# A change to a kernel

A Trainium2 kernel in raw Bass. Each change is traced through the code before it is run; then its result is given, and at the end why.

## The inputs

From the reference program:

~~~python
D_MODEL = 1024
BATCH = 1
SEQ = 512
DEPTH = 2
EPS = 1e-6
D_FF = -(-8 * D_MODEL // (3 * 256)) * 256
POOL_WINDOWS = (2, 4, 8, 16)
POOL_WIDTH = D_MODEL // 2
POOL_GROUP = POOL_WIDTH // len(POOL_WINDOWS)
HGRN_HEADS = 4
HGRN_DK = 128
HGRN_DV = (D_MODEL // 2) // HGRN_HEADS
HGRN_CHUNK = 64
HGRN_KW = HGRN_HEADS * HGRN_DK
HGRN_VW = HGRN_HEADS * HGRN_DV
HYB_IN = POOL_WIDTH + 2 * HGRN_KW + 2 * HGRN_VW
HYB_OUT = POOL_WIDTH + HGRN_VW
DIL_GROUPS = ((128, 1), (512, 4), (2048, 16))
ATT_HEADS_PER_GROUP = 8
ATT_HEAD_DIM = 64
ATT_GROUP_WIDTH = ATT_HEADS_PER_GROUP * ATT_HEAD_DIM
N_ATT_HEADS = len(DIL_GROUPS) * ATT_HEADS_PER_GROUP
ATT_QKV = 3 * len(DIL_GROUPS) * ATT_GROUP_WIDTH
ATT_OUT = ATT_GROUP_WIDTH
REL_BUCKETS = 32
REL_MAX_DIST = 2048
N_HYB = (DEPTH + 1) // 2
N_ATT = DEPTH // 2
PLE_DIM = 256
Q_BLOCK = 128
RNN_WIDTH = 512
RNN_BLOCKS = 8
CONV_WIDTH = 4
LRU_C = 8.0
DSA_HEADS = 8
DSA_HEAD_DIM = 64
IDX_HEADS = 4
IDX_DIM = 64
DSA_TOPK_MAX = 256
def setup_inputs(seed=0):
    out = dict(first_inputs(seed))
    for name, value in second_inputs(seed + 1).items():
        if name != "x":
            out[name + "_2"] = value
    return out
def setup_inputs(seed=0):
    import zlib
    import numpy as np
    out = dict(_drawn_inputs(seed))
    spreads = {}
    factors = {'hy_conv_b_2': 7.761,
     'hy_ga_b_2': 8.0,
     'hy_gx_b_2': 8.0,
     'mla_q_norm_2': 8.0,
     'mla_kv_norm_2': 8.0}
    for name, (base, spread) in spreads.items():
        noise = np.random.default_rng([zlib.crc32(name.encode()), seed]).standard_normal(out[name].shape)
        drawn = base * np.exp(spread * noise) if base else spread * noise
        out[name] = __import__('jax').numpy.asarray(drawn.astype(out[name].dtype))
    for name, factor in factors.items():
        out[name] = (out[name] * factor).astype(out[name].dtype)
    return out
~~~

## The kernel

This version passes the check below. Parts that the changes do not touch are left out, as marked.

~~~python
from contextlib import ExitStack
import numpy as np
import concourse.bass as bass
from concourse import mybir
F32 = mybir.dt.float32
F32R = mybir.dt.float32r
ACT = mybir.ActivationFunctionType
ALU = mybir.AluOpType
AX_X = mybir.AxisListType.X
P = 128
T = 512
TT = T // P
D = 1024
DC = D // P
FF = 2816
FF_PARTS = (12, 10)
# ... lines 17 to 21 left out
ATT_SCALE = 0.125
DSA_H, IDX_H, TOPK = 8, 4, 128
# ... lines 24 to 28 left out
UNIT = 2048
BIAS_PITCH = 640
def unit_plan():
    plan = [("hyb_in", DC, 256)] * 10 + [("hyb_out", DC, 256)] * 4
    ffn = []
# ... lines 34 to 39 left out
    for _ in range(4):
# ... lines 41 to 45 left out
    for _ in range(4):
# ... lines 47 to 49 left out
PLAN = unit_plan()
VEC = {}
def _vec_columns():
    at = 0
# ... lines 54 to 60 left out
NVEC = _vec_columns()
CST = {}
def _cst_columns():
    at = 0
# ... lines 65 to 69 left out
NCST = _cst_columns()
def stop_units(stop):
    u = 0
    for k in range(1, stop + 1):
        last = {1: "hyb_out", 3: "att_out", 5: "hy_out", 6: "mlp_out", 7: "mla_out", 8: "mlp_out"}.get(k, "ffn_out")
        while PLAN[u][0] != last:
            u += 1
        first = {2: FF_PARTS, 4: FF_PARTS, 6: FF2_PARTS, 8: FF2_PARTS}.get(k)
# ... lines 78 to 84 left out
def runs(plan, first):
    out, u = [], first
    while u < len(plan):
        size, k = plan[u][1] * plan[u][2], u
        while k < len(plan) and plan[k][1] * plan[k][2] == size:
            k += 1
        out.append((u, k - u, size))
        u = k
    return out
# ... lines 94 to 100 left out
        self.j, self.qks, self.adds, self.vs, self.w, self.col, self.last = j, qks, adds, vs, w, col, last
# ... lines 102 to 104 left out
class Counts:
    def __init__(self):
        self.v = {}
    def up(self, sem, by=1):
        e, o = self.v.get(id(sem), (0, 0))
        self.v[id(sem)] = (e, o + by)
        return e + (o + by)
# ... lines 112 to 114 left out
    def loop(self, eng, rounds, per):
        return Loop(self, eng, rounds, per)
class Loop:
    def __init__(self, counts, eng, rounds, per):
        self.c, self.eng, self.rounds, self.per = counts, eng, rounds, per
# ... lines 120 to 136 left out
def program(nc, a, out, stop):
    with ExitStack() as ctx:
        base = [(nc.sbuf_base + 63) // 64 * 64]
        def sb(name, shape, dt=F32, at=None):
            size = int(np.prod(shape[1:])) * 4
# ... lines 142 to 157 left out
        vecs = sb("vecs", [P, NVEC])
        cst = sb("cst", [P, NCST])
        mods = sb("mods", [P, 4, 24])
        small = sb("small", [P, 48])
        sq = sb("sq", [P, 2, T])
        tmp = sb("tmp", [P, 2, T])
        rstd = sb("rstd", [P, T])
        acc_first, acc = (q.rearrange("p (a n) -> p a n", a=2) for q in (tmp[:, 0, :], rstd[:, :]))
        assert base[0] <= nc.sbuf_usable_end, (base[0], nc.sbuf_usable_end)
        silu_c = small[:, 0:8]
        eps_rms, eps_ln = small[:, 8:9], small[:, 9:10]
        one_t = small[:, 10:11]
        spl = small[:, 12:16]
        decay = small[:, 16:20]
# ... lines 172 to 174 left out
        def vec(name, i=0, n=1):
            at, _ = VEC[name]
            return vecs[:, at + i:at + i + n]
        def con(name, i=0, n=None):
# ... lines 179 to 184 stand in the diff
            return hhi[:, c, :], hlo[:, c, :]
        zq = sb("zq", [P, 4, T], F32, sc0)
        zg = sb("zg", [P, 4, T], F32, sc0 + 8192)
# ... lines 188 to 226 left out
        pin = sb("pin", [P, 2, T], F32, sc1)
        adw_a = [sb(f"adw_a{i}", [P, UNIT], F32, (sc0, sc0 + 8192, sc1, sc1 + 8192, sc1 + 16384, sc1 + 24576)[i])
                 for i in range(6)]
# ... lines 230 to 235 stand in the diff
        s.x_in = ctx.enter_context(nc.semaphore("x_in"))
        s.raw0 = ctx.enter_context(nc.semaphore("raw0"))
        s.raw1 = ctx.enter_context(nc.semaphore("raw1"))
        s.whi_ok = ctx.enter_context(nc.semaphore("whi_ok"))
        s.wlo_ok = ctx.enter_context(nc.semaphore("wlo_ok"))
        s.ready = ctx.enter_context(nc.semaphore("ready"))
        s.mm = ctx.enter_context(nc.semaphore("mm"))
        s.ev_a = ctx.enter_context(nc.semaphore("ev_a"))
        s.ev_d = ctx.enter_context(nc.semaphore("ev_d"))
        s.silu_ok = ctx.enter_context(nc.semaphore("silu_ok"))
# ... lines 246 to 249 left out
        s.h_ok = ctx.enter_context(nc.semaphore("h_ok"))
        s.y_ok = ctx.enter_context(nc.semaphore("y_ok"))
        s.sa_ok = ctx.enter_context(nc.semaphore("sa_ok"))
        s.x_ok = ctx.enter_context(nc.semaphore("x_ok"))
        s.dv = ctx.enter_context(nc.semaphore("dv"))
# ... lines 255 to 284 left out
        s.ada_acc = ctx.enter_context(nc.semaphore("ada_acc"))
        s.nb_ok = ctx.enter_context(nc.semaphore("nb_ok"))
# ... lines 287 to 292 stand in the diff
        scratch = nc.dram_tensor("bias_rows", (3, 8, P, BIAS_PITCH), F32, kind="Internal")
        def heads_pair(hp):
            steps = []
            for j in range(TT):
                for hh in range(2):
# ... lines 298 to 301 left out
                    for g, k0, k1 in seg:
# ... lines 303 to 310 left out
        def sparse_steps():
            steps = []
            for j in range(TT):
                w, moff = P * (j + 1), P * (0, 0, 2, 5)[j]
                for h in range(DSA_H):
                    rows, i = slice(64 * (h % 2), 64 * (h % 2) + 64), len(steps)
                    mask = con("causal") if j == 0 else msk[:, moff:moff + w]
                    steps.append(Step(
                        j=j, qks=[(LB[i % 2], w, [(qk[rows, 4 + h // 2, j * P:(j + 1) * P], qk[rows, 3, 0:w])])],
                        adds=[(LB[i % 2], 0, w, bh[:, 0:w], None)], vs=[vi[:, b, 0:64] for b in range(j + 1)], w=w,
                        col=64 * h, last=h == DSA_H - 1, lag=2, scale=ATT_SCALE, nout=4, chunk=4,
# ... lines 322 to 335 left out
        plan = PLAN[:stop_units(stop)]
        offs = [0]
        for _, kc, nc_ in PLAN:
            offs.append(offs[-1] + P * kc * nc_)
        def ada_unit(k):
            return a["ada"][bass.ds(k * (P * UNIT), P * UNIT)].rearrange("(p n) -> p n", p=P)
        @block.sync
        def _(sp):
# ... lines 344 to 373 stand in the diff
        @block.gpsimd
        def _(pool):
# ... lines 376 to 380 left out
            nc.gpsimd.memset(small[:, 11:12], 0.0).then_inc(s.ready, 1)
            def low(slot, size):
                pool.wait_ge(s.whi_ok, n.up(s.whi_ok))
                nc.gpsimd.tensor_tensor(wlo[:, slot, 0:size], raw[:, slot, 0:size],
                                        whi[:, slot, 0:size].bitcast(F32), ALU.subtract).then_inc(s.wlo_ok, 1)
            for u0, count, size in runs(plan, 0):
                pairs = count // 2 if count >= 4 else 0
                if pairs:
                    with n.loop(pool, pairs, {s.whi_ok: 2}):
                        for j in range(2):
                            low((u0 + j) % 2, size)
                for u in range(u0 + 2 * pairs, u0 + count):
                    low(u % 2, size)
        @block.tensor
        def _(pe):
            n = Counts()
            st = State()
            def switch(ev):
                if st.ev is not None and st.ev is not ev:
                    pe.wait_ge(st.ev, n.at(st.ev) + 4)
                st.ev = ev
# ... lines 402 to 407 left out
            def fm_unit(slot, tile0, kc, tiles, xs, chunks=None, after=None, wid=None):
                pe.wait_ge(s.wlo_ok, n.up(s.wlo_ok))
# ... lines 410 to 434 left out
            def lin(units, xs, chunks=None, after=None):
                _, kc, w = plan[st.u]
                first = None if chunks is None else (chunks, n.at(chunks))
                for j in range(units):
                    fm_unit(st.u % 2, st.tile, kc, w // P, xs, first if j == 0 else None,
                            None if after is None else (lambda t, j=j: after(j * (w // P) + t)))
                    st.u += 1
                    st.tile += w // P
                if chunks is not None:
                    n.up(chunks, kc)
            def lin_loop(units, xs, chunks=None, after=None):
                _, kc, w = plan[st.u]
                step = 4 * P // w
                assert units % step == 0 and step % 2 == 0
                first = None if chunks is None else (chunks, n.at(chunks))
                moved = {s.wlo_ok: step, st.ev: 4}
                if after is not None:
                    moved[s.ada_acc] = 2
                with n.loop(pe, units // step, moved) as i:
                    for j in range(step):
                        fm_unit((st.u + j) % 2, st.tile + j * (w // P), kc, w // P, xs, first if j == 0 else None,
                                None if after is None else (lambda t, j=j: after(i, j * (w // P) + t)))
                st.u += units
                st.tile += units * (w // P)
                if chunks is not None:
                    n.up(chunks, kc)
            def feature_sum(k, last=DC - 1, dst=None):
                pe.wait_ge(s.sq_ok, n.up(s.sq_ok))
                pe.matmul(B4[:, :], ones, sq[:, k % 2, :], start=(k == 0), stop=(k == last)).then_inc(s.ss_mm, 1)
            def norm_sums():
                for c in range(DC):
                    feature_sum(c)
            def sums_after(t):
                if t >= 1:
# ... lines 469 to 487 stand in the diff
                    pe.matmul((B4, B5)[g % 2][:, :], vec("poolw", g * P, P), zw[:, g % 2, :], start=True, stop=True)\
                        .then_inc(s.pe_to_dve, 1)
                for h in range(HGRN_H):
                    for l in range(len(LEVELS) + 1):
                        pe.wait_ge(s.dve_to_pe, n.up(s.dve_to_pe))
                        q_, k_ = (zqe[:, l % 2, :], zke[:, l % 2, :]) if l < len(LEVELS) else (zq[:, h, :], zk[:, h, :])
                        for t in range(TT):
                            tk = slice(t * P, (t + 1) * P)
                            mm = pe.matmul((B4, B5)[l % 2][:, tk], k_[:, tk], q_[:, tk], start=True, stop=True)
# ... lines 497 to 516 left out
                    pe.matmul(B4[:, :], ones, sq[:, 0, :], start=True, stop=True).then_inc(s.pe_to_act, 1)
# ... lines 518 to 585 left out
            def layer_sums(t):
                for k in ([t - 1] if t else []) + ([t] if t == DC - 1 else []):
                    pe.wait_ge(s.sq_ok, n.up(s.sq_ok))
                    pe.matmul(B5[:, :], ones, m[:, k, :], start=(k == 0), stop=(k == DC - 1))
                    pe.matmul(B4[:, :], ones, sq[:, k % 2, :], start=(k == 0), stop=(k == DC - 1)).then_inc(s.ss_mm, 1)
            def sparse_mixer():
                switch(s.ev_a)
                lin(2, hin, s.h_ok)
                pe.wait_ge(s.wlo_ok, n.up(s.wlo_ok))
# ... lines 595 to 618 left out
            def mla_mixer():
# ... lines 620 to 626 left out
                pe.matmul(B6[:, :], con("perm"), krr, start=True, stop=True).then_inc(s.pe_to_dve, 1)
                hb = n.at(s.h_ok)
                for g in range(4):
                    fm_unit(st.u % 2, st.tile, 4, 3, hin, (s.h_ok, hb))
                    st.u, st.tile = st.u + 1, st.tile + 3
                    if g == 0:
                        pe.wait_ge(s.h_ok, hb + 6)
# ... lines 634 to 640 left out
                    pe.matmul(B6[:, :], con("perm"), qrr, start=True, stop=True).then_inc(s.pe_to_dve, 1)
# ... lines 642 to 645 left out
            def mlp():
# ... lines 647 to 650 left out
                for part in range(2):
                    switch(s.ev_a)
                    lin_loop(8, hin)
                    switch(s.ev_d)
                    if part == 0:
                        lin_loop(8, hidden, s.y_ok)
                    else:
                        lin(8, hidden, s.y_ok, layer_sums)
            def ffn(sums=None):
                switch(s.ev_d)
# ... lines 661 to 682 stand in the diff
                dilated_mixer()
            if stop > 3:
                norm_sums()
                ffn()
# ... lines 687 to 695 left out
        def _(act):
            n = Counts()
            st = State()
            def split(slot, size):
                act.wait_ge(s_raw[slot], n.up(s_raw[slot], 16))
                act.activation(whi[:, slot, 0:size], raw[:, slot, 0:size], ACT.Copy).then_inc(s.whi_ok, 1)
# ... lines 702 to 707 left out
            def read(units, per, func, dst, width=T, after=None):
                t0 = tile[0]
                for j in range(units):
                    for t in range(per):
                        k = j * per + t
                        act.wait_ge(s.mm, n.up(s.mm))
                        if t == per - 1:
                            split_next()
                        act.activation(dst(k), LB[(t0 + k) % 4][:, 0:width], func).then_inc(s.ev_a, 1)
                        n.up(s.ev_a)
                        if after is not None:
                            after(k)
                tile[0] += units * per
# ... lines 721 to 728 left out
            def root(scale, eps):
                act.activation(rstd[:, :], B4[:, :], ACT.Sqrt, bias=eps, scale=scale).then_inc(s.rms_ok, 1)
# ... lines 731 to 737 left out
            def out_tiles(units, per, src=None):
                t0 = tile[0]
                for k in range(DC):
# ... lines 741 to 746 left out
                    act.activation(sq[:, k % 2, :], b[:, :], ACT.Square).then_inc(s.sq_ok, 1)
                    act.activation(m[:, k, :], b[:, :], ACT.Copy).then_inc(s.ev_a, 1)
# ... lines 749 to 775 stand in the diff
                act.wait_ge(s.ev_d, n.up(s.ev_d, 2))
# ... lines 777 to 787 stand in the diff
                    if h >= 2:
                        act.wait_ge(s.dve_to_act, n.up(s.dve_to_act))
                    act.activation(tmp[:, h % 2, :], zk[:, h, :], ACT.Abs).then_inc(s.av, 1)
                    act.wait_ge(s.av, n.up(s.av))
                    act.activation(tmp[:, h % 2, :], tmp[:, h % 2, :], ACT.Exp, scale=-1.0).then_inc(s.av, 1)
                    act.wait_ge(s.av, n.up(s.av))
                    act.activation(tmp[:, h % 2, :], tmp[:, h % 2, :], ACT.Ln, bias=one_t).then_inc(s.act_to_dve, 1)
# ... lines 795 to 800 left out
                for h in range(HGRN_H):
# ... lines 802 to 808 left out
                    act.activation(sq[:, 0, :], B6[:, :], ACT.Square).then_inc(s.act_to_pe, 1)
                    act.wait_ge(s.pe_to_act, n.up(s.pe_to_act))
# ... lines 811 to 827 stand in the diff
                    act.wait_ge(s.ev_d, n.up(s.ev_d) + 4)
                    if k >= 2:
                        act.wait_ge(s.ss_mm, n.up(s.ss_mm))
                    act.activation(sq[:, k % 2, :], m[:, k, :], ACT.Square).then_inc(s.sq_ok, 1)
                act.wait_ge(s.ss_mm, n.up(s.ss_mm, 2))
                tile[0] += DC
                root(1.0 / D, eps_rms)
# ... lines 835 to 921 left out
            def sparse_mixer():
# ... lines 923 to 938 left out
                for t in range(4):
                    act.wait_ge(s.pe_to_act, n.up(s.pe_to_act))
                    act.activation(rg[:, 1, :], B4[:, :], ACT.Sigmoid, bias=vec("ga_b", t)).then_inc(s.av, 1)
                    act.activation(rg[:, 2, :], B5[:, :], ACT.Sigmoid, bias=vec("gx_b", t)).then_inc(s.act_to_dve, 1)
# ... lines 943 to 955 left out
            def mla_mixer():
# ... lines 957 to 965 left out
                act.activation(rstd[:, :], B4[:, :], ACT.Sqrt, bias=eps_rms, scale=1.0 / 512).then_inc(s.rms_ok, 1)
                act.activation(sq[:, 0, :], B5[:, :], ACT.Sqrt, bias=eps_rms, scale=1.0 / 256).then_inc(s.rms_ok, 1)
# ... lines 968 to 987 left out
            def mlp(i):
# ... lines 989 to 995 left out
                for part in range(2):
                    t0 = tile[0]
                    rounds = 3
                    def relu_unit(t0, j, last):
                        for t in range(2):
# ... lines 1001 to 1006 left out
                            act.activation(tmp[:, t, :], LB[(t0 + 2 * j + t) % 4][:, :], ACT.Relu).then_inc(s.ev_a, 1)
# ... lines 1008 to 1011 left out
                    st.u += 2 * rounds
# ... lines 1013 to 1015 left out
                    if part == 0:
                        for _ in range(8):
                            act.wait_ge(s.mm, n.up(s.mm))
                            split_next()
# ... lines 1020 to 1036 stand in the diff
                write_bias()
                dilated_mixer()
            if stop > 3:
                pre_norm(3)
                ffn()
# ... lines 1042 to 1050 left out
        def _(v):
            n = Counts()
            tile = [0]
            def chain(ins):
                ins.then_inc(s.dv, 1)
                v.wait_ge(s.dv, n.up(s.dv))
# ... lines 1057 to 1064 left out
            def pre_norm(ls):
                recip()
                for c in range(DC):
                    if c >= 2:
                        v.wait_ge(s.h_ok, n.at(s.h_ok))
# ... lines 1070 to 1074 left out
            def low_part(c, shift):
                v.wait_ge(s.hi_ok, n.up(s.hi_ok))
                v.scalar_tensor_tensor(hlo[:, c, :], tmp[:, c % 2, :], shift, hhi[:, c, :].bitcast(F32),
                                       ALU.add, ALU.subtract).then_inc(s.h_ok, 1)
# ... lines 1079 to 1087 left out
            def ada_products(slot, landed, k, acc=acc):
                v.wait_ge(landed, n.up(landed, 16))
                v.wait_ge(s.ada_mm, n.up(s.ada_mm))
                b = acc[:, k % 2, :]
                chain(v.tensor_scalar(b, slot[:, 0:256], silu_c[:, 0:1], None, ALU.mult))
                for c in range(1, DC):
                    ins = v.scalar_tensor_tensor(b, slot[:, c * 256:c * 256 + 256], silu_c[:, c:c + 1], b,
                                                 ALU.mult, ALU.add)
# ... lines 1096 to 1111 stand in the diff
                tile[0] += k
# ... lines 1113 to 1121 stand in the diff
                    b = tmp[:, h % 2, :]
# ... lines 1123 to 1128 stand in the diff
                    src, k, w = zu[:, g, :], 1, 0
                    bufs = (tmp[:, 0, :], tmp[:, 1, :])
                    while k < win:
# ... lines 1132 to 1134 left out
                        chain(v.tensor_tensor(dst[:, k:T], src[:, k:T], src[:, 0:T - k], ALU.add))
# ... lines 1136 to 1142 left out
                    v.tensor_tensor(d[:, 0:16], src[:, 0:16], con("inv", 16 * g, 16), ALU.mult).then_inc(s.dv, 1)
# ... lines 1144 to 1147 left out
                for g in range(2, 4):
                    v.wait_ge(s.pe_to_dve, n.up(s.pe_to_dve))
                    v.wait_ge(s.y_ok, n.at(s.y_ok))
# ... lines 1151 to 1153 left out
                for h in range(HGRN_H):
                    v.wait_ge(s.y_ok, n.at(s.y_ok))
# ... lines 1156 to 1173 left out
                    def collect(l, done=s.dv):
# ... lines 1175 to 1179 left out
                        else:
                            chain(v.tensor_tensor(zt[:, :, :], ps, mask, ALU.mult))
                            v.tensor_tensor(za[:, :, :], za[:, :, :], zt[:, :, :], ALU.add).then_inc(done, 1)
# ... lines 1183 to 1210 left out
                    chain(v.scalar_tensor_tensor(zs[:, 1, :], zs[:, 0, :], decay[:, 1:2], B7[:, P:2 * P],
                                                 ALU.mult, ALU.add))
                    v.scalar_tensor_tensor(zs[:, 2, :], zs[:, 1, :], decay[:, 2:3], B7[:, 2 * P:3 * P],
                                           ALU.mult, ALU.add).then_inc(s.dve_to_pe, 1)
                    n.up(s.dve_to_pe)
                    v.wait_ge(s.act_to_dve, n.up(s.act_to_dve))
                    chain(v.reciprocal(rstd[:, :], rstd[:, :]))
                    chain(v.tensor_tensor(tmp[:, 0, :], B6[:, :], rstd[:, :], ALU.mult))
                    chain(v.scalar_tensor_tensor(tmp[:, 0, :], tmp[:, 0, :], vec("out_norm"), zg[:, h, :],
# ... lines 1220 to 1225 stand in the diff
                moved = {s.mm: 4, s.sa_ok: 2, s.dv: 2, s.ev_d: 4}
                if ada:
# ... lines 1228 to 1235 stand in the diff
                            .then_inc(s.ev_d, 2)
                        v.wait_ge(s.ev_d, n.up(s.ev_d, 2) + 4)
# ... lines 1238 to 1254 stand in the diff
                        .then_inc(s.ev_d, 1)
                    n.up(s.ev_d)
                tile[0] += DC
                post_norm(ls)
# ... lines 1259 to 1264 left out
            def attention(steps):
                for i in range(len(steps) + 3):
                    if i < len(steps):
                        q = steps[i]
                        if q.slope is not None:
                            v.scalar_tensor_tensor(bh[:, 0:q.w], q.slope[1], q.slope[0], q.slope[2],
                                                   ALU.mult, ALU.add).then_inc(s.dv, 1)
                            v.wait_ge(s.dv, n.up(s.dv))
                        v.wait_ge(s.sc_mm, n.up(s.sc_mm))
                        for k, (bank, at, w, add, _) in enumerate(q.adds):
# ... lines 1275 to 1279 left out
                            else:
                                v.scalar_tensor_tensor(q.S[:, i % 2, at:at + w], src, q.scale, add,
                                                       ALU.mult, ALU.add).then_inc(done, 1)
# ... lines 1283 to 1318 left out
                v.wait_ge(s.y_ok, n.at(s.y_ok))
# ... lines 1320 to 1372 left out
            def sparse_mixer():
# ... lines 1374 to 1399 left out
                for t in range(4):
# ... lines 1401 to 1403 left out
                    for k in range(3):
                        d = 3 - k
                        ins = v.scalar_tensor_tensor(xc[:, d:T], xr[:, t, 0:T - d], cw(k), xc[:, d:T],
# ... lines 1407 to 1429 left out
                    v.wait_ge(s.y_ok, n.at(s.y_ok))
# ... lines 1431 to 1435 left out
            def rotate(first, src):
# ... lines 1437 to 1439 left out
                for h in range(4):
                    r = slice(32 * h, 32 * h + 32)
                    ins = v.tensor_tensor(qk[64:96, first + h, :], tmp[r, 0, :], tmp[r, 1, :], ALU.add)
                    if h < 3:
                        chain(ins)
                ins.then_inc(s.dve_to_pe, 1)
                v.wait_ge(s.dve_to_pe, n.up(s.dve_to_pe))
            def mla_mixer():
# ... lines 1448 to 1456 left out
                v.wait_ge(s.h_ok, n.at(s.h_ok))
# ... lines 1458 to 1464 left out
            def mlp(i):
# ... lines 1466 to 1470 left out
                for k in range(8):
                    v.wait_ge(s.mm, n.up(s.mm))
                    v.tensor_tensor(m[:, k, :], m[:, k, :], LB[(tile[0] + k) % 4][:, :], ALU.mult)\
                        .then_inc(s.ev_d, 1)
                    n.up(s.ev_d)
                tile[0] += 8
                for part in range(2):
                    t0 = tile[0]
                    with n.loop(v, 4, {s.mm: 4, s.ev_a: 4, s.dv: 4, s.sa_free: 4}) as r:
                        for t in range(4):
# ... lines 1481 to 1487 left out
                            v.tensor_tensor(lo, sq[:, t % 2, :], hi.bitcast(F32), ALU.subtract).then_inc(s.y_ok, 1)
                    n.up(s.y_ok, 16)
                    tile[0] += 16
                    if part == 0:
                        for k in range(8):
                            v.wait_ge(s.mm, n.up(s.mm))
                            v.tensor_tensor(m[:, k, :], m[:, k, :], LB[(tile[0] + k) % 4][:, :], ALU.add)\
                                .then_inc(s.ev_d, 1)
                            n.up(s.ev_d)
                        tile[0] += 8
                add_tiles(False)
                layer_norm("ln2_g", "ln2_b", i, i == 0 and stop > 6)
# ... lines 1500 to 1512 stand in the diff
            if stop > 1:
                ffn(1, True)
# ... lines 1515 to 1517 left out
            if stop > 3:
                ffn(3)
# ... lines 1520 to 1529 left out
def weight_stream(v):
# ... lines 1531 to 1540 left out
    def ffn(l):
        wi, wo, c0 = v["ffn_w_in"][l], v["ffn_w_out"][l], 0
        for k in FF_PARTS:
            for c in range(c0, c0 + k):
                out.append(block_of(wi, full, span(c * P, P) + span(FF + c * P, P)))
            cols_in(wo, span(0, D), P, rows(c0, k))
            c0 += k
    def mlp(l):
        cols_in(v["ple_w_gate_2"][l], span(0, D))
        cols_in(v["ple_w_proj_2"][l], span(0, D), 512, rows(0, 2))
        c0 = 0
# ... lines 1552 to 1558 left out
        at = lambda kind, g: span(kind * 1536 + g * 512 + hp * P, P)
# ... lines 1560 to 1588 left out
def small_vectors(v):
    col = lambda q: np.asarray(q).reshape(-1, P).T
# ... lines 1591 to 1601 left out
def constants():
    p, f = np.arange(P)[:, None], np.arange(P)[None, :]
    level = []
# ... lines 1605 to 1614 left out
    for i in range(P):
        first = i % 32 < 16
# ... lines 1617 to 1656 left out
~~~

## The check

Each version is built for the chip and then run in the instruction-level simulator with its race detector on. The run must end, and the outputs must be finite and agree with the reference within bounds. A version can fail by a data race, a semaphore race, a deadlock, NaN or inf, wrong values, a read of memory that it has not written, or a refusal by the build. The simulator fills memory that was never written with NaN and refuses most reads of bytes that still belong to an earlier tile.

## Change 1, to the kernel above

~~~diff
--- before.py
+++ after.py
@@ -179,6 +179,7 @@
             at, size = CST[name]
             return cst[:, at + i:at + i + (n or size)]
         ident, ones = con("ident"), con("ones")
+        acc_ffn = con("level", 0, T).rearrange("p (a n) -> p a n", a=2)
         def hidden(c):
             return ghi[:, c, :], glo[:, c, :]
         def hin(c):
@@ -230,6 +231,7 @@
         adw_b = [sb(f"adw_b{i}", [P, UNIT], F32, (g0_at, g0_at + 8192, sc1 - 16384, sc1 - 8192)[i])
                  for i in range(4)]
         adw_c = [adw_a[1], adw_a[3]]
+        ada_first = adw_a + adw_b[0:2]
         s = Semaphores()
         s.vecs_in = ctx.enter_context(nc.semaphore("vecs_in"))
         s.cst_in = ctx.enter_context(nc.semaphore("cst_in"))
@@ -287,6 +289,9 @@
         s.hi_ok = ctx.enter_context(nc.semaphore("hi_ok"))
         ada_b_in = [ctx.enter_context(nc.semaphore(f"ada_b_in{i}")) for i in range(4)]
         ada_in = [ctx.enter_context(nc.semaphore(f"ada_in{i}")) for i in range(6)]
+        ada_first_in = ada_in + ada_b_in[0:2]
+        s.c_in = ctx.enter_context(nc.semaphore("c_in"))
+        s.ones_in = ctx.enter_context(nc.semaphore("ones_in"))
         s_raw = (s.raw0, s.raw1)
         LB = [ctx.enter_context(nc.psum_tensor(f"lin{i}", [P, T], F32)) for i in range(4)]
         B4, B5, B6, B7 = (ctx.enter_context(nc.psum_tensor(f"bank{i}", [P, T], F32)) for i in range(4, 8))
@@ -344,30 +349,68 @@
             n = Counts()
             def load(dst, src, which):
                 sp.dma_start(dst, src).then_inc(which, 16)
-            load(vecs[:, :], a["vecs"], s.vecs_in)
-            load(cst[:, :], a["cst"], s.cst_in)
-            load(x[:, :, :], a["x"], s.x_in)
-            for j in range(6):
-                load(adw_a[j][:, :], ada_unit(j), ada_in[j])
             def unit(slot, off, size):
                 load(raw[:, slot, 0:size], a["w"][bass.ds(off, P * size)].rearrange("(p n) -> p n", p=P), s_raw[slot])
-            for u in range(2):
-                unit(u, offs[u], plan[u][1] * plan[u][2])
-            for j in range(6, 12):
+            load(vecs[:, 0:8], a["vecs"][:, 0:8], s.c_in)
+            load(cst[:, 0:2 * P], a["cst"][:, 0:2 * P], s.ones_in)
+            for k in range(4):
+                load(ada_first[k][:, :], ada_unit(k), ada_first_in[k])
+            load(x[:, :, :], a["x"], s.x_in)
+            for k in range(4, 6):
+                load(ada_first[k][:, :], ada_unit(k), ada_first_in[k])
+            unit(0, offs[0], UNIT)
+            load(vecs[:, 8:NVEC], a["vecs"][:, 8:NVEC], s.vecs_in)
+            for k in range(6, 8):
+                load(ada_first[k][:, :], ada_unit(k), ada_first_in[k])
+            unit(1, offs[1], UNIT)
+            load(cst[:, 2 * P:NCST], a["cst"][:, 2 * P:NCST], s.cst_in)
+            for k in range(8, 10):
+                load(adw_b[k - 6][:, :], ada_unit(k), ada_b_in[k - 6])
+            def next_unit(u, size):
+                sp.wait_ge(s.wlo_ok, n.up(s.wlo_ok))
+                unit(u % 2, offs[u], size)
+            n.up(s.ada_acc, 4)
+            def ring(k):
                 sp.wait_ge(s.ada_acc, n.up(s.ada_acc))
-                load(adw_a[j - 6][:, :], ada_unit(j), ada_in[j - 6])
-            for j in range(4):
-                load(adw_b[j][:, :], ada_unit(12 + j), ada_b_in[j])
-            for u0, count, size in runs(plan, 2):
-                pairs = count // 2 if count >= 4 else 0
-                if pairs:
-                    with n.loop(sp, pairs, {s.wlo_ok: 2}) as i:
-                        for j in range(2):
-                            sp.wait_ge(s.wlo_ok, n.up(s.wlo_ok))
-                            unit((u0 + j) % 2, i * (2 * P * size) + (offs[u0] + j * P * size), size)
-                for u in range(u0 + 2 * pairs, u0 + count):
-                    sp.wait_ge(s.wlo_ok, n.up(s.wlo_ok))
-                    unit(u % 2, offs[u], size)
+                load(adw_b[(k - 6) % 4][:, :], ada_unit(k), ada_b_in[(k - 6) % 4])
+            for u, ks in ((2, ()), (3, (10, 11, 12, 13)), (4, (14, 15, 16)), (5, (17, 18, 19)), (6, (20, 21)),
+                          (7, (22, 23)), (8, ()), (9, ()), (10, ()), (11, ())):
+                next_unit(u, UNIT)
+                for k in ks:
+                    ring(k)
+            sp.wait_ge(s.y_ok, 8)
+            for k in range(2):
+                load(adw_c[k][:, :], ada_unit(24 + k), ada_in[k])
+            for u in (12, 13, 14, 15):
+                next_unit(u, UNIT)
+            n.up(s.ada_acc, 4)
+            def ffn_units(u0, pairs, k0):
+                with n.loop(sp, pairs, {s.wlo_ok: 2, s.ada_acc: 2}) as i:
+                    for j in range(2):
+                        sp.wait_ge(s.ada_acc, n.up(s.ada_acc))
+                        load(adw_c[j][:, :], ada_unit(i * 2 + (k0 + j)), ada_in[j])
+                        sp.wait_ge(s.wlo_ok, n.up(s.wlo_ok))
+                        unit((u0 + j) % 2, i * (2 * P * UNIT) + (offs[u0] + j * P * UNIT), UNIT)
+            def plain_units(first, last):
+                for u0, count, size in runs(plan[:last], first):
+                    pairs = count // 2 if count >= 4 else 0
+                    if pairs:
+                        with n.loop(sp, pairs, {s.wlo_ok: 2}) as i:
+                            for j in range(2):
+                                sp.wait_ge(s.wlo_ok, n.up(s.wlo_ok))
+                                unit((u0 + j) % 2, i * (2 * P * size) + (offs[u0] + j * P * size), size)
+                    for u in range(u0 + 2 * pairs, u0 + count):
+                        next_unit(u, size)
+            ffn_units(16, 5, 26)
+            for k in range(2):
+                sp.wait_ge(s.ada_acc, n.up(s.ada_acc))
+                load(adw_c[k][:, :], ada_unit(36 + k), ada_in[k])
+            plain_units(26, 36)
+            ffn_units(36, 4, 38)
+            for k in range(2):
+                sp.wait_ge(s.ada_acc, n.up(s.ada_acc))
+                load(adw_c[k][:, :], ada_unit(46 + k), ada_in[k])
+            plain_units(44, len(plan))
             sp.wait_ge(s.x_ok, 8 * stop)
             sp.dma_start(out, x[:, :, :]).then_inc(s.out_ok, 16)
             sp.wait_ge(s.out_ok, 16)
@@ -469,19 +512,34 @@
                     feature_sum(t - 1)
                 if t == DC - 1:
                     feature_sum(t)
-            def ada_sum(k, col, acc=acc):
+            def ada_sum(slot, col, acc=acc):
                 pe.wait_ge(s.ada_acc, n.up(s.ada_acc))
                 for f in range(2):
-                    mm = pe.matmul(B5[:, bass.ds(col + f, 1)], acc[:, k % 2, f * P:f * P + P], ones[:, 0:1],
+                    mm = pe.matmul(B5[:, bass.ds(col + f, 1)], acc[:, slot, f * P:f * P + P], ones[:, 0:1],
                                    start=True, stop=True)
                 mm.then_inc(s.ada_mm, 1)
+            def ada_sums_first():
+                slot = 0
+                for k in range(8):
+                    if k in (2, 5):
+                        pe.wait_ge(ada_first_in[k], 16)
+                        for f in range(2):
+                            for c in range(DC):
+                                at = c * 256 + f * P
+                                pe.matmul(B5[:, 2 * k + f:2 * k + f + 1], ada_first[k][:, at:at + P],
+                                          silu_c[:, c:c + 1], start=(c == 0), stop=(c == DC - 1))
+                    else:
+                        ada_sum(slot % 2, 2 * k, acc_first)
+                        slot += 1
             def hgrn_mixer():
                 switch(s.ev_a)
-                lin(6, hin, s.h_ok, lambda t: ada_sum(t, 2 * t))
-                for _ in range(2):
+                lin(6, hin, s.h_ok, lambda t: t and ada_sum((t - 1) % 2, 16 + 2 * (t - 1)))
+                for half in range(2):
                     pe.wait_ge(s.wlo_ok, n.up(s.wlo_ok))
                     tok_unit(st.u % 2, st.tile, DC, 256, 0, 256, hin)
                     st.u, st.tile = st.u + 1, st.tile + 4
+                    for k in range(19 + 3 * half, 22 + 2 * half):
+                        ada_sum(k % 2, 2 * k)
                 lin(2, hin)
                 for g in range(4):
                     pe.wait_ge(s.dve_to_pe, n.up(s.dve_to_pe))
@@ -661,22 +719,23 @@
                 lin_loop(FF_PARTS[0], hin, s.h_ok, sums and sums(0))
                 switch(s.ev_a)
                 lin_loop(8, hidden, s.y_ok)
+                switch(s.ev_d)
+                lin_loop(FF_PARTS[1], hin, None, sums and sums(24))
                 if sums:
                     for k in range(2):
-                        ada_sum(k, 24 + 2 * k)
-                switch(s.ev_d)
-                lin_loop(FF_PARTS[1], hin, None, sums and sums(28))
+                        ada_sum(k, 44 + 2 * k, acc_ffn)
                 lin(8, hidden, s.y_ok, sums_after)
             pe.wait_ge(s.ready, 1)
+            pe.wait_ge(s.ones_in, 16)
+            pe.wait_ge(s.silu_ok, 1)
+            ada_sums_first()
+            norm_sums()
             pe.wait_ge(s.vecs_in, 16)
             pe.wait_ge(s.cst_in, 16)
-            for k in range(12):
-                ada_sum(k, 2 * k, acc_first)
-            norm_sums()
             hgrn_mixer()
             if stop > 1:
                 norm_sums()
-                ffn(lambda col: lambda i, t: None if t % 2 else ada_sum(t // 2, i * 4 + (col + t)))
+                ffn(lambda col: lambda i, t: ada_sum(t // 2, i * 4 + (col + t - 1), acc_ffn) if t % 2 else None)
             if stop > 2:
                 norm_sums()
                 bias_rows()
@@ -749,27 +808,17 @@
                     n.up(s.ev_a)
                 act.wait_ge(s.ss_mm, n.up(s.ss_mm, 2))
                 tile[0] += DC
-            def load_ada(j, k):
-                act.wait_ge(s.ada_acc, n.up(s.ada_acc))
-                act.dma_start(adw_c[j][:, :], ada_unit(k)).then_inc(ada_in[j], 16)
-            def swiglu_in(size, ada=None):
+            def swiglu_in(size):
                 t0 = tile[0]
                 rounds = size // 2 - 1
-                moved = {s.mm: 4, s.ev_d: 4, s_raw[0]: 16, s_raw[1]: 16}
-                if ada is not None:
-                    moved[s.ada_acc] = 2
-                with n.loop(act, rounds, moved) as i:
+                with n.loop(act, rounds, {s.mm: 4, s.ev_d: 4, s_raw[0]: 16, s_raw[1]: 16}):
                     for j in range(2):
                         silu_pair(t0, j)
                         split((st.u + j) % 2, UNIT)
-                        if ada is not None:
-                            load_ada(j, i * 2 + (ada + 2 + j))
                 st.u += 2 * rounds
                 for j in range(2):
                     silu_pair(t0, j)
                     split_next()
-                    if ada == 24:
-                        load_ada(j, 36 + j)
                 tile[0] += 2 * size
             def silu_pair(t0, j):
                 act.wait_ge(s.mm, n.up(s.mm))
@@ -777,11 +826,8 @@
                 act.activation(tmp[:, j, :], LB[(t0 + 2 * j) % 4][:, :], ACT.Silu).then_inc(s.sa_ok, 1)
                 act.wait_ge(s.mm, n.up(s.mm))
             def hgrn_mixer():
-                def load_ada(j):
-                    act.wait_ge(s.ada_acc, 12 + j + 1)
-                    act.dma_start(adw_b[j % 4][:, :], ada_unit(16 + j)).then_inc(ada_b_in[j % 4], 16)
-                read(2, 2, ACT.Silu, lambda k: zq[:, k, :], after=load_ada)
-                read(2, 2, ACT.Silu, lambda k: zg[:, k, :], after=lambda k: load_ada(4 + k))
+                read(2, 2, ACT.Silu, lambda k: zq[:, k, :])
+                read(2, 2, ACT.Silu, lambda k: zg[:, k, :])
                 read(2, 2, ACT.Copy, lambda k: zk[:, k, :])
                 for h in range(HGRN_H):
                     act.wait_ge(s.ev_a, n.at(s.ev_a) + 4)
@@ -811,17 +857,10 @@
                     act.activation(rstd[:, :], B4[:, :], ACT.Sqrt, bias=eps_rms, scale=1.0 / P).then_inc(s.act_to_dve, 1)
                 out_tiles(4, 2)
                 root(1.0 / D, eps_rms)
-            def ffn(ada=False):
-                if ada:
-                    n.up(s.ada_acc, 24)
-                    for k in range(2):
-                        act.dma_start(adw_c[k][:, :], ada_unit(24 + k)).then_inc(ada_in[k], 16)
-                swiglu_in(FF_PARTS[0], 24 if ada else None)
+            def ffn():
+                swiglu_in(FF_PARTS[0])
                 read(8, 1, ACT.Copy, lambda k: m[:, k, :])
-                if ada:
-                    for k in range(2):
-                        load_ada(k, 38 + k)
-                swiglu_in(FF_PARTS[1], 38 if ada else None)
+                swiglu_in(FF_PARTS[1])
                 for k in range(DC):
                     act.wait_ge(s.mm, n.up(s.mm))
                     split_next()
@@ -1020,17 +1059,17 @@
                         tile[0] += 8
                         n.up(s.ev_d, 8)
                 z_squares(1, lambda c: vec("ln2_b", 8 * i + c), i == 0 and stop > 6)
-            act.wait_ge(s.vecs_in, 16)
+            act.wait_ge(s.c_in, 16)
             act.wait_ge(s.ready, 1)
             act.activation(silu_c, vec("c", 0, 8), ACT.Silu).then_inc(s.silu_ok, 1)
-            for u in range(2):
-                split(u, plan[u][1] * plan[u][2])
             act.wait_ge(s.x_in, 16)
+            split(0, UNIT)
             pre_norm(0, None)
+            split(1, UNIT)
             hgrn_mixer()
             if stop > 1:
                 pre_norm(1)
-                ffn(True)
+                ffn()
             if stop > 2:
                 load_bias()
                 pre_norm(2)
@@ -1096,16 +1135,16 @@
                     if c < DC - 1:
                         chain(ins)
                 ins.then_inc(s.ada_acc, 1)
-            def modulation(l0, nl):
+            def mod_sums(l, c0, c1, col):
+                chain(v.tensor_tensor(mods[:, l, c0:c1], B5[:, col + c0:col + c1], vec("ada_b", 24 * l + c0, c1 - c0),
+                                      ALU.add))
+            def mod_scale(l):
+                chain(v.scalar_tensor_tensor(mods[:, l, 8:16], mods[:, l, 8:16], 1.0, vec("norm_pre", 8 * l, 8),
+                                             ALU.add, ALU.mult))
+            def mod_gate(l):
+                chain(v.tensor_tensor(mods[:, l, 16:24], mods[:, l, 16:24], vec("norm_post", 8 * l, 8), ALU.mult))
+            def mods_done():
                 v.wait_ge(s.ada_mm, n.at(s.ada_mm) + 2)
-                md = mods[:, l0:l0 + nl, :]
-                chain(v.tensor_tensor(md, B5[:, 0:24 * nl].rearrange("p (l f) -> p l f", l=nl),
-                                      vec("ada_b", 24 * l0, 24 * nl).rearrange("p (l f) -> p l f", l=nl), ALU.add))
-                chain(v.scalar_tensor_tensor(md[:, :, 8:16], md[:, :, 8:16], 1.0,
-                                             vec("norm_pre", 8 * l0, 8 * nl).rearrange("p (l f) -> p l f", l=nl),
-                                             ALU.add, ALU.mult))
-                chain(v.tensor_tensor(md[:, :, 16:24], md[:, :, 16:24],
-                                      vec("norm_post", 8 * l0, 8 * nl).rearrange("p (l f) -> p l f", l=nl), ALU.mult))
             def skip(k):
                 n.up(s.mm, k)
                 n.up(s.ev_a, k)
@@ -1113,9 +1152,8 @@
             def halves(ap, m_):
                 return ap.rearrange("p (b two j) -> p b two j", two=2, j=m_)
             def hgrn_mixer():
-                for k in range(12):
-                    ada_products(adw_b[k % 4], ada_b_in[k % 4], k)
-                modulation(1, 1)
+                for k in range(8, 24):
+                    ada_products(adw_b[(k - 6) % 4], ada_b_in[(k - 6) % 4], k)
                 skip(24)
                 for h in range(HGRN_H):
                     v.wait_ge(s.act_to_dve, n.up(s.act_to_dve))
@@ -1123,6 +1161,12 @@
                     chain(v.scalar_tensor_tensor(b, zk[:, h, :], 0.0, b, ALU.min, ALU.subtract))
                     chain(v.tensor_tensor_scan(zb[:, h, :], con("reset"), b, 0.0, ALU.mult, ALU.add))
                     v.tensor_tensor(zk[:, h, :], b, zk[:, h, :], ALU.subtract).then_inc(s.dve_to_act, 1)
+                mods_done()
+                mod_sums(0, 16, 24, 0)
+                mod_sums(1, 0, 24, 24)
+                mod_gate(0)
+                mod_scale(1)
+                mod_gate(1)
                 v.wait_ge(s.act_to_dve, n.up(s.act_to_dve, 4))
                 v.wait_ge(s.ev_a, n.at(s.ev_a) + 4)
                 for g, win in enumerate(POOL_WINDOWS):
@@ -1220,6 +1264,8 @@
                                                  ALU.mult, ALU.mult))
                     split_chunk(tmp[:, 0, :], hidden(4 + h), s.y_ok)
                 n.up(s.dve_to_act, HGRN_H * (1 + len(LEVELS) + 2))
+                for k in range(2):
+                    ada_products(adw_c[k], ada_in[k], k, acc_ffn)
                 skip(8)
             def swiglu_in(size, ada=False):
                 t0 = tile[0]
@@ -1228,8 +1274,6 @@
                     moved.update({s.dv: 2 + 2 * (DC - 1), s.ada_mm: 2, ada_in[0]: 16, ada_in[1]: 16})
                 with n.loop(v, size // 2, moved) as i:
                     for j in range(2):
-                        if ada:
-                            ada_products(adw_c[j], ada_in[j], j)
                         v.wait_ge(s.sa_ok, n.up(s.sa_ok))
                         v.wait_ge(s.mm, n.up(s.mm, 2))
                         v.tensor_tensor(sq[:, j, :], tmp[:, j, :], LB[(t0 + 2 * j + 1) % 4][:, :], ALU.mult)\
@@ -1238,17 +1282,20 @@
                         hi, lo = (q[:, bass.ds(i * 2 + j, 1), :].rearrange("p a t -> p (a t)") for q in (ghi, glo))
                         chain(v.tensor_copy(hi, sq[:, j, :]))
                         v.tensor_tensor(lo, sq[:, j, :], hi.bitcast(F32), ALU.subtract).then_inc(s.y_ok, 1)
+                        if ada:
+                            ada_products(adw_c[j], ada_in[j], j, acc_ffn)
                 tile[0] += 2 * size
             def ffn(ls, ada=False):
                 pre_norm(ls)
                 swiglu_in(FF_PARTS[0], ada)
-                if ada:
-                    for k in range(2):
-                        ada_products(adw_c[k], ada_in[k], k)
                 skip(8)
                 swiglu_in(FF_PARTS[1], ada)
                 if ada:
-                    modulation(2, 2)
+                    mods_done()
+                    for l in (2, 3):
+                        mod_sums(l, 0, 24, 24 * (l - 2))
+                        mod_scale(l)
+                        mod_gate(l)
                 for k in range(DC):
                     v.wait_ge(s.mm, n.up(s.mm))
                     v.tensor_tensor(m[:, k, :], m[:, k, :], LB[(tile[0] + k) % 4][:, :], ALU.add)\
@@ -1500,13 +1547,17 @@
             v.memset(small[:, 26:27], 0.0).then_inc(s.ev_d, 4)
             v.memset(small[:, 27:28], 0.0).then_inc(s.ev_a, 4)
             v.memset(small[:, 28:29], 0.0).then_inc(s.sa_free, 2)
-            v.wait_ge(s.vecs_in, 16)
-            v.wait_ge(s.cst_in, 16)
             v.memset(small[:, 29:30], 0.0).then_inc(s.ada_mm, 2)
             v.wait_ge(s.silu_ok, 1)
-            for k in range(12):
-                ada_products(adw_a[k % 6], ada_in[k % 6], k, acc_first)
-            modulation(0, 1)
+            for i, k in enumerate((0, 1, 3, 4, 6, 7)):
+                ada_products(ada_first[k], ada_first_in[k], i, acc_first)
+            for k in (2, 5):
+                n.up(ada_first_in[k], 16)
+            mods_done()
+            v.wait_ge(s.vecs_in, 16)
+            mod_sums(0, 0, 16, 0)
+            mod_scale(0)
+            v.wait_ge(s.cst_in, 16)
             pre_norm(0)
             hgrn_mixer()
             post_norm(0)
~~~

### Trace

**Step 1. Hunks in diff order.**
- `acc_ffn` views constant `level`, 512 columns, as two slots of 256.
- `ada_first` is adw_a[0..5] plus adw_b[0..1]; `ada_first_in` matches. New semaphores are `c_in` and `ones_in`.
- SP: vecs and cst are loaded in two parts each. All ada units now come from SP, interleaved with weight units.
- PE: `ada_sum` takes a slot. `ada_sums_first` covers units 0-7, with 2 and 5 done directly in B5. hgrn and ffn sums are re-placed.
- ACT: ada DMAs are gone, it waits for `c_in`, and split(1) follows pre_norm(0).
- DVE: `modulation` is divided. hgrn products cover 8-23, two products use `acc_ffn` at the end of hgrn, ffn products follow y, and the start-up order changes.

**Step 2. Direct sums in B5.** Can units 2 and 5 differ from the product path? The old path forms sum over c of `slot[:, c*256...]*silu_c[:, c]` and contracts partitions with ones. The new one accumulates eight matmuls of `[P,128]` against `silu_c[:, c:c+1]`: the same sum. The c loop is innermost, so no other start falls inside a group. A start clears written-bits over the bank, not data, as the Trainium skill's PSUM page says; finished columns survive. Both operands are F32 in SBUF. PE waits `silu_ok` and `ada_first_in[k]` at 16.

**Step 3. First slots and counts.** DVE runs 0,1,3,4,6,7 with i=0..5. PE slots are 0,1,0,1,0,1: they match. ada_mm starts at 2; product i waits for i+1, so product 2 waits for 3, the first sum. `mods_done` waits 6+2=8, reached by unit 7's sum. PE matmuls complete in order, so the direct groups are done as well. `mod_sums(0,0,16,0)` reads B5[0:16]. PE then writes B4, and B5 next only after ada_acc 7, which DVE raises after pre_norm. There is no bank conflict.

**Step 4. hgrn indices.** t=1..11 gives units 8..18, slot (t-1)%2, columns 16..36 as starts. DVE's slot is k%2, so 8→0 and 18→0. Half 0 adds 19,20,21; half 1 adds 22,23. Sixteen sums meet sixteen products. `mods_done` waits 22+2=24, and increments total 2+6+16=24. `mod_sums(0,16,24,0)` and `(1,0,24,24)` read columns 16-23 and 24-47, as written.

**Step 5. Ring reuse.** `n.up(s.ada_acc, 4)` makes ring(10) wait for 5. The fifth product is unit 6, which sat in adw_b[0]. ring(11) waits for 6, unit 7. ring(12) waits for 7, unit 8. ring(23) waits for 18, and the eighteenth product is unit 19, in adw_b[1]: (23-6)%4=1. DVE's index and semaphores agree, each buffer having its own.

**Step 6. Does SP's order deadlock?**
- u=3 waits wlo 2; ACT's split(1) follows pre_norm(0), which needs DVE only up to pre_norm.
- ring(13) needs unit 9's product, which needs first-phase sums only.
- u=4 waits wlo 3: split of unit 2 follows tile 1. ring(16) needs product 12, hence sum 10 at t=3, in unit 1, loaded.
- ring(19) needs product 15, sum 13 at t=6, unit 3, loaded.
- ring(21) needs sum 15 at t=8, unit 4, loaded. ring(23) needs sum 17 at t=10, unit 5, loaded.
- Sums 19-21 need unit 6, issued before ring(20).

**Step 7. ACT and DVE cycle?** ACT at h=2 waits for dve_to_act, which DVE gives after product 23. That product waits for sum 21, issued after the first tok unit. Tiles 12-15 need only evacuations of 8-11, which the zk read does. Sums 22 and 23 follow the second tok unit, which may need ACT beyond its h loop; DVE waits for them in `mods_done`, placed after its own h loop. ACT can therefore leave. The lines of the tok evacuation are left out, but the printed order closes the cycle.

**Step 8. rstd and tmp.** acc_first lies in tmp; pre_norm on DVE writes tmp after `mods_done`. acc lies in rstd: root for layer 0 needs norm_sums, and the later Sqrt on ACT follows `pe_to_act`, issued by PE after sum 23. PE's next B5 write in hgrn waits for `dve_to_pe`, after the chained mod_sums.

**Step 9. adw_c loads.** adw_a[1] is sc0+8192, exactly zg. SP waits `s.y_ok, 8`. Four pool chunks and four head chunks give 8, and head 3's zg read is chained before its split_chunk. adw_a[3] shares sc1 with hgrn scratch; DVE had waited for PE and ACT for that head. From there to ffn, hidden, m, h, tmp, sq and rstd are used; the old ffn used those beside adw_c, so no overlap follows. SP's earlier units 8-11 need wlo at most 10, so the wait for 8 cannot hold itself up.

**Step 10. ffn ring.** SP has counted 4+14+4=22; load(26) waits for 23, unit 24's product. The first loop loads 26..35 with weights 16..25, then 36,37 wait for 33,34. Product 34 follows weight unit 22, already issued in trip 3. plain_units covers 26..35; then 38..45 with 36..43; then 46,47. Products number 2+12+10=24, units 24..47.

PE: t=1,3 give slots 0,1 and columns 4i, 4i+2; part one is 0..23, part two 24..43, the tail 44,46. moved has 2 for ada_acc, ada_mm and SP's ada_acc. dv: (1+7)*2=16, equal to 2+14. Final `mods_done` waits 46+2=48, the exact total. Product 26 waits for ada_mm 25, sum 24 after tile 1, which does not need DVE past `pre_norm(1)`.

**Step 11. Split constants.** ACT reads vec("c") after c_in, provided c occupies columns 0-7; ident and ones must be the first 256 columns. `_vec_columns` and `_cst_columns` are left out. ACT no longer waits for vecs_in, but later reads of other vectors follow DVE signals given after DVE's vecs_in wait. DVE waits for cst_in before hgrn constants; PE waits for both before hgrn.

**Step 12. acc_ffn.** Does anything read `level` later? The printed mask use is DVE's in hgrn, before the first write. PE reads slots after ada_acc; DVE reuses slot k only after sum k-2 by ada_mm. Whether `level` spans 512 columns is not printed; if shorter, a following constant would be damaged. Nothing printed shows that.

**Step 13. Weighing.** No fault was found. The riskiest access is the early adw_c load over zg and hgrn scratch, closed by `sp.wait_ge(s.y_ok, 8)`. The remaining doubt is the unseen layout of constants and scratch, which would give wrong values or a race. The forecast is a pass.

Verdict before the run: it passes the check (chance of passing: 78 in 100).

### Result

The version passed the check. It also gave the right result on a Trainium2 chip.

## Why change 1 passed

A near version was refused by the build:

~~~text
ValueError: I-733: Engine Pool is invalid for TensorScalarPtr instruction. Must be DVE. A scalar_tensor_tensor runs only on the Vector engine (DVE), and the compiler refuses the program. Use nc.vector.scalar_tensor_tensor
  line 1715, in kernel: program(nc, aps, out, STOP)
  line 420, in program: @block.gpsimd
  line 440, in _: ins = nc.gpsimd.scalar_tensor_tensor(b, ada_first[k][:, c * 256:c * 256 + 256],
~~~

From that version to this one (the hunks that bear on the fault; one other is left out):

~~~diff
--- before.py
+++ after.py
@@ -163,6 +163,5 @@
         tmp = sb("tmp", [P, 2, T])
         rstd = sb("rstd", [P, T])
-        acc_first, acc_pool, acc = (q.rearrange("p (a n) -> p a n", a=2)
-                                    for q in (tmp[:, 0, :], tmp[:, 1, :], rstd[:, :]))
+        acc_first, acc = (q.rearrange("p (a n) -> p a n", a=2) for q in (tmp[:, 0, :], rstd[:, :]))
         assert base[0] <= nc.sbuf_usable_end, (base[0], nc.sbuf_usable_end)
         silu_c = small[:, 0:8]
@@ -430,15 +427,4 @@
                 nc.gpsimd.tensor_tensor(wlo[:, slot, 0:size], raw[:, slot, 0:size],
                                         whi[:, slot, 0:size].bitcast(F32), ALU.subtract).then_inc(s.wlo_ok, 1)
-            pool.wait_ge(s.silu_ok, 1)
-            for half, k in enumerate((2, 5)):
-                pool.wait_ge(ada_first_in[k], 16)
-                b = acc_pool[:, half, :]
-                ins = nc.gpsimd.tensor_scalar(b, ada_first[k][:, 0:256], silu_c[:, 0:1], None, ALU.mult)
-                for c in range(1, DC):
-                    ins.then_inc(s.pv, 1)
-                    pool.wait_ge(s.pv, n.up(s.pv))
-                    ins = nc.gpsimd.scalar_tensor_tensor(b, ada_first[k][:, c * 256:c * 256 + 256],
-                                                         silu_c[:, c:c + 1], b, ALU.mult, ALU.add)
-                ins.then_inc(s.acc_pool, 1)
             for u0, count, size in runs(plan, 0):
                 pairs = count // 2 if count >= 4 else 0
@@ -537,8 +523,10 @@
                 for k in range(8):
                     if k in (2, 5):
-                        pe.wait_ge(s.acc_pool, 1 + k // 5)
+                        pe.wait_ge(ada_first_in[k], 16)
                         for f in range(2):
-                            pe.matmul(B5[:, 2 * k + f:2 * k + f + 1], acc_pool[:, k // 5, f * P:f * P + P],
-                                      ones[:, 0:1], start=True, stop=True)
+                            for c in range(DC):
+                                at = c * 256 + f * P
+                                pe.matmul(B5[:, 2 * k + f:2 * k + f + 1], ada_first[k][:, at:at + P],
+                                          silu_c[:, c:c + 1], start=(c == 0), stop=(c == DC - 1))
                     else:
                         ada_sum(slot % 2, 2 * k, acc_first)
@@ -740,4 +728,5 @@
             pe.wait_ge(s.ready, 1)
             pe.wait_ge(s.ones_in, 16)
+            pe.wait_ge(s.silu_ok, 1)
             ada_sums_first()
             norm_sums()
~~~

Units 2 and 5 were the easiest place to break. Their products leave DVE, and they need an engine that may form them. The near version used Pool: `nc.gpsimd.scalar_tensor_tensor(b, ada_first[k]...`. The build refused it: "Engine Pool is invalid for TensorScalarPtr instruction. Must be DVE". That rule comes from the message. The near Pool block's `tensor_scalar` was not the instruction named.

This version drops `acc_pool` and forms the sums on PE: `pe.matmul(B5[:, 2 * k + f:2 * k + f + 1], ada_first[k][:, at:at + P], silu_c[:, c:c + 1], start=(c == 0), stop=(c == DC - 1))`. Contraction over partitions and eight accumulated values of c give the same sum as product then ones.

The group comes with two new waits: `pe.wait_ge(ada_first_in[k], 16)` for the data and `pe.wait_ge(s.silu_ok, 1)` for `silu_c`. No run shows what happens without them. The c loop is innermost, so no other `start` falls inside a group. The PSUM page says a start clears the bank's written-bits, not its data, so finished columns of B5 survive.

DVE keeps its counts in line with `n.up(ada_first_in[k], 16)` for 2 and 5, and `mods_done()` waits for 6 + 2 = 8, after both direct groups in PE order.

The trace in hindsight. The forecast was right. Step 2 decided the new PE path; steps 3 to 6 and 10 closed the counts, and recounting confirms 8, 24 and 48 for the three `mods_done()` waits, and ring(23) at 18 freed by unit 19. Steps 7, 9, 11 and 12 leaned in part on left-out lines: the tok evacuation, the scratch layout, the column tables and the width of `level`. The pass shows that these raised no fault in the simulator, and the chip run gave the right result; neither prints the layout itself. The trace never tested the engine choice that the near version got wrong, but this version has no such instruction. It named no second fault.

To carry over. When products move off DVE, check that the new engine may run each instruction (`scalar_tensor_tensor` is DVE only, by the message), and that its waits cover every operand it now reads directly.
